# A change to a kernel

A Trainium2 kernel in raw Bass. Each change is traced through the code before it is run; then its result is given, and at the end why.

## The inputs

From the reference program:

~~~python
D_MODEL = 1024
BATCH = 1
SEQ = 256
DEPTH = 1
GRID_W = 64
CTX_LEN = 256
HEAD_DIM = 64
A_HEADS = 4
R_HEADS = 4
R_DK = 64
R_DV = 128
A_QK = A_HEADS * 2 * HEAD_DIM
A_V = A_HEADS * 2 * HEAD_DIM
R_QK = R_HEADS * R_DK
R_V = R_HEADS * R_DV
D_IN = 2 * A_QK + A_V + 2 * R_QK + 2 * R_V
D_MIX = A_V + R_V
Q_BLOCK = 128
RET_CHUNK = 128
ROPE_BASE = 10000.0
N_EXPERTS = 64
N_GROUPS = 8
TOPK_GROUPS = 4
TOP_K = 8
D_EXPERT = D_MODEL // 4
D_SHARED = D_MODEL // 4
ROUTED_SCALE = 2.5
MOE_BLOCK = 128
NORM_EPS = 1e-6
DEPTH_2 = 2
CHUNK = 64
N_EVEN = (DEPTH_2 + 1) // 2
N_ODD = DEPTH_2 // 2
DEEPNORM_ALPHA = (2.0 * DEPTH_2) ** 0.25
DEEPNORM_BETA = (8.0 * DEPTH_2) ** -0.25
D_FF = 2816
N_SUB = 3
LN_EPS = 1e-5
RMS_EPS = 1e-6
NEG_INF = -1e30
A_HEADS_2 = 8
A_HEAD_DIM = 64
A_WIDTH = A_HEADS_2 * A_HEAD_DIM
IDX_HEADS = 8
IDX_DIM = 64
TOPK_MAX = 256
SPARSE_Q_BLOCK = 32
B_HEADS = 4
B_HEAD_DIM = 128
B_WIDTH = B_HEADS * B_HEAD_DIM
CONV_K = 4
EVEN_IN = sum(EVEN_SIZES)
C_HEADS = 16
def setup_inputs(seed=0):
    out = dict(first_inputs(seed))
    for name, value in second_inputs(seed + 1).items():
        if name != "x":
            out[name + "_2"] = value
    return out
def setup_inputs(seed=0):
    import zlib
    import numpy as np
    out = dict(_drawn_inputs(seed))
    spreads = {}
    factors = {'lambda_k1': 8.0,
     'lambda_q2': 8.0,
     'mod_b_2': 3.779,
     'gdn_a_log_2': 8.0,
     'gdn_dt_bias_2': 2.959,
     'gdn_norm_g_2': 8.0,
     'mla_q_norm_g_2': 8.0,
     'mla_kv_norm_g_2': 8.0}
    for name, (base, spread) in spreads.items():
        noise = np.random.default_rng([zlib.crc32(name.encode()), seed]).standard_normal(out[name].shape)
        drawn = base * np.exp(spread * noise) if base else spread * noise
        out[name] = __import__('jax').numpy.asarray(drawn.astype(out[name].dtype))
    for name, factor in factors.items():
        out[name] = (out[name] * factor).astype(out[name].dtype)
    return out
~~~

## The kernel

This version passes the check below. Parts that the changes do not touch are left out, as marked.

~~~python
import math
from contextlib import ExitStack
import numpy as np
import concourse.bass as bass
from concourse import mybir
P = 128
D = 1024
KT = D // P
T = 256
TT = T // P
HALF = 256
N_EXP = 64
# ... lines 13 to 22 left out
C_QK = 96
# ... lines 24 to 36 left out
CAP = 64
N_BASE = N_EXP // 2
N_OVER = 16
N_PAIRS = N_BASE + N_OVER
N_BLOCKS = 2 * N_OVER
CELLS = 5
IN_FLIGHT = 2
PACED = CELLS
LOOKAHEAD = 4
NOWHERE = 1.0e6
FIRST_MODS = 12
DECAY_AT = (2, 4, 6)
# ... lines 49 to 55 stand in the diff
    base, over = list(range(2, N_BASE // 2)), list(range(N_BASE // 2, N_PAIRS // 2))
    while base or over:
        out += over[:1] + base[:2]
        over, base = over[1:], base[2:]
    return out
HYB_COLS = [0, 256, 512, 768, 1536, 1792, 1024, 1280, 2120, 2376, 2632, 2888, 3144, 3400, 3664, 3920]
PAIRS = pair_order()
CHUNKS = chunk_order()
PARAMS = {}
_at = 0
for _name, _n in [("norm1_g", 8), ("norm2_g", 8), ("final_g", 8), ("c", 8), ("c_ctx", 8), ("c2", 8),
# ... lines 67 to 72 left out
def shape_constants():
    p = np.arange(P)
    ident = np.eye(P, dtype=np.float32)
    ones = np.ones((P, P), np.float32)
    t = np.arange(T)
    inv = (np.float32(10000.0) ** (-np.arange(16, dtype=np.float32) / np.float32(16))).astype(np.float32)
    d = p % 64
    axis, half, f = d // 32, (d % 32) // 16, d % 16
    pos = np.where(axis[:, None] == 0, (t // 64)[None, :], (t % 64)[None, :]).astype(np.float32)
    ang = (pos * inv[f][:, None]).astype(np.float32).astype(np.float64)
    cos, sin = np.cos(ang).astype(np.float32), np.sin(ang).astype(np.float32)
    swap = np.zeros((P, P), np.float32)
# ... lines 85 to 89 left out
    always = np.concatenate([ident, ones, cos, sin, swap], axis=1)
    i = np.arange(T)[None, :]
    fwd, bwd = [], []
    for kt in range(2):
# ... lines 94 to 96 left out
    for kt in range(2):
# ... lines 98 to 102 left out
    dist = np.concatenate(fwd + bwd, axis=1).astype(np.float32)
    dirs = np.concatenate(mf + mb, axis=1).astype(np.float32)
# ... lines 105 to 110 left out
    chunk = np.concatenate(levels + [ii >= jj, ii > jj], axis=1).astype(np.float32)
    rot = np.zeros((P, C_QK + 1), np.float32)
    for q in range(16):
        rot[64 + 16 + q, 64 + q] = -1.0
        rot[64 + q, 64 + 16 + q] = 1.0
        rot[64 + q, C_QK] = inv[q]
        rot[80 + q, C_QK] = inv[q]
    heads = np.zeros((4, 4 * P), np.float32)
    for h in range(4):
        heads[h, h * P:(h + 1) * P] = 1.0
    tok = np.arange(T)
    before = np.concatenate([(kt * P + p)[:, None] < tok[None, :] for kt in range(2)], axis=1).astype(np.float32)
    wide = lambda row: np.broadcast_to(np.asarray(row, np.float32)[None, :], (P, len(row)))
    own = np.stack([8 * p, 8 * (P + p), p + 1, P + p + 1], axis=1).astype(np.float32)
    rows = np.zeros((P, P), np.float32)
# ... lines 126 to 132 stand in the diff
    ALU = mybir.AluOpType
    ACT = mybir.ActivationFunctionType
    AX = mybir.AxisListType.X
    ctx = ExitStack()
    with ctx:
        sems = {}
        def S(name):
            if name not in sems:
                sems[name] = ctx.enter_context(nc.semaphore(name))
            return sems[name]
# ... lines 143 to 153 left out
        GW = sb("expert_weight", [P, 2, T])
        RR = sb("rinv", [P, 2 * T])
        MEAN = sb("mean", [P, T])
        K0 = sb("always", [P, 896])
# ... lines 158 to 167 left out
        IDX = sb("moe_index", [P, N_PAIRS, 2], I32)
        EIDX = sb("moe_expert_rows", [P, N_BLOCKS], I32)
        WS = sb("moe_slot_weight", [P, N_PAIRS])
        PS = ctx.enter_context(nc.psum_tensor("ps", [P, 8, 512], F32))
        IDN, ONES = K0[:, 0:128], K0[:, 128:256]
# ... lines 173 to 193 left out
        uses = {}
        def take(name, bank, full=None, free=None):
# ... lines 196 to 213 left out
        def plan(name, bank, full=None, free=None):
            return settle(take(name, bank, full, free))
# ... lines 216 to 222 left out
        for n in range(8):
            load(A["ada_early"][n], SLOT, ("ada_slot_done", n // 2 + 1))
# ... lines 225 to 233 left out
        for n in range(12):
# ... lines 235 to 240 left out
            load(A["w_in"][n], SLOT, rel)
# ... lines 242 to 264 left out
                load(w[n], SLOT, u.full)
        plan_out("wout", A["w_out"])
        plan("ms_second", 0)
        plan("router", 1, free=("router_sigmoid", 1))
        for n in range(4):
            plan(f"h2t{n}", 3 + n)
        plan("sh_gate", 2, free=("hidden_ready", 1))
        plan("sh_up", 0, free=("hidden_ready", 1))
        plan("rank", 1)
        for n in range(4):
            plan(f"sh_y{n}", 3 + n, full=("units_down", 1))
# ... lines 276 to 281 stand in the diff
            plan(f"mx{i}b", 1)
            plan(f"mg{i}", 2 + i % 2)
# ... lines 284 to 289 stand in the diff
        OVER_AT = [i for i in range(N_PAIRS) if PAIRS[i] >= N_BASE]
        NEED = []
        for i in range(N_PAIRS + 1):
            if i in BASE_AT:
                NEED += [(BASE_AT.index(i), "up_a"), (BASE_AT.index(i), "up_b")]
            if i - 1 in BASE_AT:
                NEED.append((BASE_AT.index(i - 1), "down"))
        CELL = {part: n for n, part in enumerate(NEED)}
        def cell(q, part):
            b = 7 + 2 * ((CELL[q, part] + 1) % CELLS)
            return BIG[:, b:b + 2, :]
        def cell_read(n):
            q, part = NEED[n]
            return uses[f"my{BASE_AT[q]}b" if part == "down" else f"mg{BASE_AT[q]}"].full
# ... lines 304 to 310 stand in the diff
        ffns = 0
        def plan_units(tag, n, gate, up, down):
            nonlocal unit0, ffns
            q = Use()
            q.n, q.unit0, q.L0, q.sum0, q.down0 = n, unit0, len(loads), ffns * (n - 1 + FAST_CHUNKS), ffns * DOWN_CHUNKS
            q.turn0, q.made0 = 4 * ffns, ffns * (n - 1)
            for e in range(n):
                used = ("hidden_ready", unit0 + e + 1)
                a = 4 * (e % 2)
                if e == 0:
                    plan(f"{tag}_gate0", 0, free=used)
# ... lines 322 to 343 left out
        def plan_ffn(tag, l, s):
            plan_units(tag, FFN_UNITS, A["ffn_gate"][2 * l + s], A["ffn_up"][2 * l + s], A["ffn_down"][2 * l + s])
# ... lines 346 to 372 left out
        for n, kind in enumerate(hyb_slots):
# ... lines 374 to 376 left out
            load(A["hyb_in"][n], SLOT, u.full)
        def plan_attn(tag, heads):
            for h in range(heads):
# ... lines 380 to 418 left out
        plan_out("hout", A["hyb_w_out"])
# ... lines 420 to 425 left out
        for n, w in enumerate([256, 256, 160]):
            u = plan(f"ml{n}", n, free=("latent_copied", n + 1))
            load(A[f"mla_in{n}"], KT * w, u.full)
# ... lines 429 to 435 left out
        for n in range(4):
            load(A["mla_q_up"][n], 3 * 384, uses[f"mq{2 * n + 1}"].full)
# ... lines 438 to 443 left out
        for n in range(2):
            load(A["mla_kv_up"][n], 2 * 1024, uses[f"mv{2 * n + 1}"].full)
        plan_attn("mla", 16)
        plan_out("mout", A["mla_w_out"])
# ... lines 448 to 450 left out
        def wait(eng, pair):
            eng.wait_ge(S(pair[0]), pair[1])
        def slot_view(L, width, kt=KT):
# ... lines 454 to 468 left out
        EB = ar(7168, 4, T)
        SD = AXS.rearrange("p (s k) t -> p s k t", s=2)
        ATTM = HID[:, :, :, :].rearrange("p a b t -> p (a b) t")
        RETM = U_IN[:, 4:8, :]
        MSQ = ar(13568, KT, T)
        SEL4 = ar(17664, 4, P)
        DIST = SQ[:, :, :].rearrange("p (a k) t -> p a k t", a=2)
        ADROW = [buf[0:2, a].rearrange("p b t -> p (b t)") for buf in (SIL, HID) for a in range(2)]
        ROWS = ar(0, 2, 8, D)
        H2T = SQ[:, :, :].rearrange("p (t a) n -> p t (a n)", t=2)
# ... lines 479 to 484 stand in the diff
        SH_UP = BIG[:, 2:4, :].rearrange("p a n -> p (a n)").rearrange("p (k g n) -> p k g n", k=KT, g=2)
        SH_DOWN = BIG[:, 4, :].rearrange("p (k n) -> p k n", k=2)
        C_ROW = AACC[:, :, :].rearrange("p a n -> p (a n)")
        C2_EARLY = SIL[:, :, :, :].rearrange("p a b t -> p (a b t)")
        P1 = MEAN[:, 0:4 * N_PAIRS].rearrange("p (l t b) -> p l t b", t=2, b=2)
        DW = K0[:, 256:256 + 12 * N_PAIRS].rearrange("p (l t b c) -> p l t b c", t=2, b=2, c=3)
        OH = [GW[:, :, :].rearrange("p a t -> p (a t)").rearrange("p (q s) -> p q s", s=CAP),
              BC[:, :].rearrange("p (q s) -> p q s", s=CAP)]
        BEFORE = GW
        C_SLOT, C_ROW0, C_TOK, C_J64, C_J = MC[:, 0:64], MC[:, 64:66], MC[:, 66:68], MC[:, 68:100], MC[:, 100:132]
# ... lines 495 to 497 left out
        TAB = PS[:, 7, 0:6 * N_PAIRS].rearrange("p (l c) -> p l c", c=6)
# ... lines 499 to 532 left out
        VV = ar(10752, 2, D)
# ... lines 534 to 588 left out
        y_of = lambda kt: PS[:, 4 + kt // 2, (kt % 2) * T:(kt % 2 + 1) * T]
        pi32 = float(np.float32(math.pi))
# ... lines 591 to 594 left out
        def _(sp):
            for s in range(2):
                sp.dma_start(XS[:, s].rearrange("p k t -> p (k t)"), A["streams"][s]).then_inc(S("streams_in"), 16)
            sp.dma_start(K0[:, :], A["k_always"][:, :]).then_inc(S("always_in"), 16)
            def fetch(L):
                view, n = loads[L]
                if L >= SLOTS:
                    wait(sp, released[L - SLOTS])
                sp.dma_start(WR[:, L % SLOTS, 0:n], view).then_inc(S(f"weights_in{L % SLOTS}"), 16)
# ... lines 604 to 608 left out
            def shared(name, dst, slots):
                for slot in slots:
                    wait(sp, released[18 + slot])
                sp.dma_start(dst, A[name]).then_inc(S(f"{name}_in"), 16)
            def base(q, part, *free):
                n = CELL[q, part]
                if n >= CELLS:
                    wait(sp, cell_read(n - CELLS))
                for f in free:
                    wait(sp, f)
                if n >= PACED:
                    wait(sp, cell_in(n - IN_FLIGHT))
                if part == "down":
                    src = A["exp_down"][2 * q * P:(2 * q + 2) * P, :].rearrange("(e p) n -> p e n", e=2)
                else:
                    expert = 2 * q + (part == "up_b")
                    src = A["exp_up"][expert * P:(expert + 1) * P, :].rearrange("p (a n) -> p a n", a=2)
                sp.dma_start(cell(q, part), src).then_inc(S(cell_in(n)[0]), 16)
            shared("shared_up", BIG[:, 2:4, :].rearrange("p a n -> p (a n)"), (0, 1))
            base(0, "up_a", uses["do3"].full, ("ret_weights", 4))
            base(0, "up_b", uses["ro3"].full)
            base(1, "up_a", ("mix_ready", 1))
            base(1, "up_b")
            shared("shared_down", BIG[:, 4, :], (2,))
            base(0, "down", released[23])
            for n in range(4):
                wait(sp, uses[f"h2t{n}"].free)
            for tt in range(TT):
                sp.dma_start(h2_rows[tt * P:(tt + 1) * P, :], H2T[:, tt, :]).then_inc(S("h2_stored"), 16)
# ... lines 638 to 655 stand in the diff
            fetch_all(ph["ffn1"].L0, FFN_LOADS)
            fetch_all(ph["ffn2"].L0, FFN_LOADS)
            fetch_all(L_MLA, 3)
            fetch_all(L_QUP, 4)
            fetch_all(L_KVUP, 2)
            fetch_all(out_loads["mout"], 4)
            fetch_all(ph["ffn3"].L0, FFN_LOADS)
            for n in range(4):
                sp.wait_ge(S("result_ready"), 2 * n + 2)
                sp.dma_start(out[:, 2 * n:2 * n + 2, :], X[:, 2 * n:2 * n + 2, :]).then_inc(S("out_stored"), 16)
            sp.wait_ge(S("out_stored"), 16 * 4)
        @block.tensor
        def _(pe):
# ... lines 669 to 671 left out
            def open_bank(name):
                u = uses[name]
                if u.prev is not None:
                    wait(pe, u.prev.free)
                return PS[:, u.bank]
            def full(ins, name):
                ins.then_inc(S(uses[name].full[0]), 1)
# ... lines 679 to 696 left out
            for q in range(16):
                if q % 4 == 0:
                    pe.wait_ge(S("ada_row_copied"), q // 4 + 1)
                last = nc.tensor.transpose(b[:, 2 * q:2 * q + 2], ADROW[q // 4][:, (q % 4) * P:(q % 4 + 1) * P],
                                           IDN[0:2, 0:2])
# ... lines 702 to 744 left out
            def diff_scores(u):
# ... lines 746 to 748 left out
                for m in range(2):
                    b = PS[:, uses[f"ds{u}a"].bank + m]
                    full(mm(b[:, :], DQ[64 * m:64 * m + 64, h, qt * P:(qt + 1) * P], DK[64 * m:64 * m + 64, h, :],
                            start=True, stop=True), f"ds{u}" + "ab"[m])
# ... lines 753 to 759 left out
            def diff_turn(u):
                pe.wait_ge(S("diff_weights"), u + 1)
                b = open_bank(f"dt{u}")
                for kb in range(4):
                    last = nc.tensor.transpose(b[:, kb * P:(kb + 1) * P], PR[:, u % 2, 0, kb * P:(kb + 1) * P], IDN)
                full(last, f"dt{u}")
            def ret_scores(h):
# ... lines 767 to 769 left out
                for m in range(2):
# ... lines 771 to 775 left out
                    full(last, f"rs{h}" + "ab"[m])
# ... lines 777 to 860 left out
            for kt in range(KT):
# ... lines 862 to 864 left out
                for tt in range(TT):
# ... lines 866 to 868 left out
            for n in range(4):
                b = open_bank(f"h2t{n}")
                tt, half = n // 2, n % 2
                for q in range(4):
                    last = nc.tensor.transpose(b[:, q * P:(q + 1) * P], U_IN[:, 4 * half + q, tt * P:(tt + 1) * P], IDN)
# ... lines 874 to 887 left out
            for kt in range(TT):
# ... lines 889 to 898 left out
            def table(k):
                pe.wait_ge(S("onehot"), k + 1)
                for a in range(2):
                    lp = 2 * CHUNKS[k] + a
                    for tt in range(TT):
                        last = mm(TAB[:, lp, :], OH[k % 2][:, 4 * a + 2 * tt:4 * a + 2 * tt + 2, :],
# ... lines 905 to 911 left out
            for q, src in enumerate((ROUTE_G, ROUTE_D)):
                for tt in range(TT):
                    last = nc.tensor.transpose(b[0:N_EXP, q * T + tt * P:q * T + (tt + 1) * P], src[:, tt, :], IDN)
            full(last, "ov_a")
            b = open_bank("ov_b")
            for tt in range(TT):
                nc.tensor.transpose(b[0:N_EXP, tt * P:(tt + 1) * P], ROUTE_W[:, tt, :], IDN)
            for q, src in enumerate((OV_BEG, OV_END)):
                last = nc.tensor.transpose(b[0:N_EXP, T + q * P:T + (q + 1) * P], src, IDN)
            full(last, "ov_b")
            pe.wait_ge(S("routed"), CHOSEN)
            for q in range(3):
                for tt in range(TT):
                    mm(OVP[:, q, tt, :], OV_T[:, q, tt * P:(tt + 1) * P], OV_SEL, start=True, stop=True)
            full(mm(OVE, C_EROW, OV_SEL, start=True, stop=True), "ov_p")
            def gather_in(i):
                bs = [open_bank(f"mx{i}{x}") for x in "ab"]
                pe.wait_ge(S(f"rows_in{i % LOOKAHEAD}"), 16 * (i // LOOKAHEAD + 1))
                for k in range(KT):
                    last = nc.tensor.transpose(bs[k // 4][:, (k % 4) * P:(k % 4 + 1) * P], XG[i % LOOKAHEAD][:, k * P:(k + 1) * P], IDN)
                    if k % 4 == 3:
                        full(last, f"mx{i}{'ab'[k // 4]}")
            def gate_up(i):
                b = open_bank(f"mg{i}")
                for x in "ab":
# ... lines 937 to 952 left out
            def hidden_turn(i):
# ... lines 954 to 956 left out
                for m in range(2):
                    last = nc.tensor.transpose(b[:, m * P:(m + 1) * P], h[:, m, :], IDN)
                full(last, f"mh{i}")
            def down(i):
                bs = [open_bank(f"my{i}{y}") for y in "ab"]
# ... lines 962 to 971 left out
                for y in range(2):
# ... lines 973 to 976 left out
                    full(last, f"my{i}{'ab'[y]}")
            gather_in(0)
            for i in range(N_PAIRS):
                gate_up(i)
                if i:
                    hidden_turn(i - 1)
                if i + 1 < N_PAIRS:
                    gather_in(i + 1)
                if i:
                    down(i - 1)
                for k in (2 + 2 * i, 3 + 2 * i):
                    if k < len(CHUNKS):
                        if k % 2 == 0:
# ... lines 990 to 1007 stand in the diff
            def fast(banks, w, sums, turned, src, k0, half, sums_at, first=True, last=True):
                x, y = (PS[:, b, :] for b in banks)
                at = lambda z, r: z[:, r * P:(r + 1) * P]
                block = lambda i, j: w[:, j * half:(j + 1) * half, i * P:(i + 1) * P]
                tok = lambda j, t: src[:, k0 + j * half:k0 + (j + 1) * half, t * P:(t + 1) * P]
                terms = [(at(x, 0), block(0, 0), tok(0, 0)), (at(y, 0), block(0, 1), tok(1, 0)),
                         (at(y, 2), block(1, 1), turned[:, 3]), (at(x, 1), sums[:, 0], turned[:, 0]),
                         (at(x, 3), sums[:, 1], turned[:, 1]), (at(x, 2), sums[:, 2], turned[:, 2]),
                         (at(y, 1), sums[:, 3], tok(1, 1))]
                for n, (dst, a, b) in enumerate(terms):
# ... lines 1018 to 1023 left out
            def units(tag, phase, norm):
# ... lines 1025 to 1048 left out
                def down(p, c):
# ... lines 1050 to 1065 left out
                    else:
                        for kt in range(DOWN_KT[c]):
                            for m in range(2):
                                ins = mm(y_of(6 + m), w[:, kt, m * P:(m + 1) * P], HIDA[:, k0 + kt, :],
# ... lines 1070 to 1101 left out
            def indexer():
# ... lines 1103 to 1108 left out
                for tt in range(TT):
# ... lines 1110 to 1115 left out
                for n in range(8):
                    r = slice(64 * (n % 2), 64 * (n % 2) + 64)
                    b = open_bank(f"ix{n}")
                    for qt in range(TT):
# ... lines 1120 to 1155 left out
            def scores_of(tag, score):
                def scores(h):
                    b = open_bank(f"{tag}_s{h}")
                    for qt in range(TT):
# ... lines 1160 to 1163 left out
            def attention(tag, heads, scores, value, probs, att, beside=None, begun=False):
                k0 = {"dsa": 0, "mla": 8}[tag]
                def product(h):
# ... lines 1167 to 1170 left out
                    for kb in range(TT):
                        last = mm(o[:, (h % 2) * T:(h % 2 + 1) * T], value(h // 2, kb), att[:, h % 2, kb, :],
                                  start=kb == 0, stop=kb == TT - 1)
# ... lines 1174 to 1180 left out
                for h in range(heads):
                    if h + 2 < heads:
# ... lines 1183 to 1185 left out
                    for kb in range(TT):
                        for qt in range(TT):
                            last = nc.tensor.transpose(b[:, kb * T + qt * P:kb * T + (qt + 1) * P],
                                                       probs[:, h % 2, qt, kb * P:(kb + 1) * P], IDN)
# ... lines 1190 to 1194 left out
                product(heads - 1)
# ... lines 1196 to 1214 left out
            for n in range(2, BZ_AT):
                if n == 6:
                    indexer()
                if n == BZ_AT - 1:
# ... lines 1219 to 1222 left out
                    for tt in range(TT):
                        mm(b[0:4, tt * P:(tt + 1) * P], s_g[:, 4 * tt:4 * tt + 4], incl_, start=True, stop=True)
                    for tt in range(TT):
                        last = nc.tensor.transpose(b[0:4, T + tt * P:T + (tt + 1) * P], s_beta[:, 4 * tt:4 * tt + 4], IDN)
# ... lines 1227 to 1233 left out
            for tt in range(TT):
                last = nc.tensor.transpose(b[:, 4 * tt:4 * tt + 4], GRW[:, tt * P:(tt + 1) * P], IDN[0:4, 0:4])
# ... lines 1236 to 1250 left out
            def values_turned(n):
                b = open_bank(f"gd_v{n}")
                for m in range(4):
                    h, tt = 2 * n + m // 2, m % 2
                    last = nc.tensor.transpose(b[:, m * P:(m + 1) * P], QKV[:, 8 + h, tt * P:(tt + 1) * P], IDN)
                full(last, f"gd_v{n}")
            def keys_turned():
                b = open_bank("gd_k0")
                for h in range(4):
                    last = nc.tensor.transpose(b[:, h * P:(h + 1) * P], QKV[:, 4 + h, 0:P], IDN)
                full(last, "gd_k0")
            for n in range(2):
                pe.wait_ge(S("inv_masked"), n + 1)
                b = open_bank(f"gx0_{n}")
                for m in range(4):
                    last = nc.tensor.transpose(b[:, m * P:(m + 1) * P], GOFF[:, 4 * n + m, :], IDN)
# ... lines 1267 to 1378 left out
            for n in range(2):
# ... lines 1380 to 1390 left out
                for tt in range(TT):
# ... lines 1392 to 1409 left out
        def _(act):
# ... lines 1411 to 1413 left out
            def full(name):
                wait(act, uses[name].full)
                return PS[:, uses[name].bank]
            def freed(ins, name):
                ins.then_inc(S(uses[name].free[0]), 1)
            act.dma_start(COLS[:, :], A["cols"]).then_inc(S("cols_in"), 16)
# ... lines 1420 to 1433 left out
            act.dma_start(SQ[:, :, :].rearrange("p a t -> p (a t)"), A["k_dist"][:, :]).then_inc(S("router_in"), 16)
            act.dma_start(RW[:, :, :].rearrange("p k n -> p (k n)"), A["router"]).then_inc(S("router_in"), 16)
            act.dma_start(BEFORE[:, :, :].rearrange("p a n -> p (a n)"), A["k_before"][:, :]).then_inc(S("router_in"), 16)
            act.dma_start(MC[:, :], A["k_moe"][:, :]).then_inc(S("router_in"), 16)
# ... lines 1438 to 1463 left out
            def diff_exp(u):
# ... lines 1465 to 1467 left out
                for m in range(2):
                    b = full(f"ds{u}" + "ab"[m])
# ... lines 1470 to 1538 left out
            def y_copy(i):
                b = full(f"my{i}a")
                if i == 2:
                    act.wait_ge(S("h2_stored"), 32)
                if i >= 4:
                    act.wait_ge(S(f"y_out{i % 4}"), 16 * (i // 4))
                freed(go(YB[i % 4][:, 0:512], b, ACT.Copy), f"my{i}a")
            xt_copy(0)
            for i in range(N_PAIRS):
                silu(i)
                if i + 1 < N_PAIRS:
# ... lines 1550 to 1552 left out
            y_copy(N_PAIRS - 1)
# ... lines 1554 to 1592 left out
            def exps_of(tag, logits, probs):
                def exps(h):
# ... lines 1595 to 1597 left out
                    for qt in range(TT):
# ... lines 1599 to 1636 left out
            def attention(tag, heads, exps, att, beside=None, begun=False):
# ... lines 1638 to 1646 left out
                for h in range(heads):
# ... lines 1648 to 1654 left out
                    if h + 2 < heads:
# ... lines 1656 to 1660 left out
                pair_out(heads // 2 - 1)
# ... lines 1662 to 1718 left out
            for n in range(2):
# ... lines 1720 to 1724 left out
                for tt in range(TT):
# ... lines 1726 to 1732 left out
        def _(pool):
            def spread(dst, src, name):
                pool.dma_start(dst, src.to_broadcast([P] + list(src.shape[1:]))).then_inc(S(name), 16)
            pool.dma_start(SM[:, 0:80], A["spread_small"]).then_inc(S("spread_in"), 16)
            pool.dma_start(BC[:, 0:256], A["spread_lambda"]).then_inc(S("spread_in"), 16)
            pool.dma_start(POSC[:, :], A["position_cols"]).then_inc(S("spread_in"), 16)
            spread(POSI[:, :], A["positions_2"][0:1, :], "spread_in")
            pool.wait_ge(S("ada_slot_done"), 3)
            spread(C_ROW, A["c_row"], "c_row_in")
            def mod_load(key, src):
                slot, k = mod_at[key]
                if k:
                    pool.wait_ge(S(f"mod_used{slot}"), k)
                pool.dma_start(MR[:, slot, :], src).then_inc(S(f"mod_in{slot}"), 16)
            for a in range(ADA_LATE):
                mod_load(("ada", a), A["ada_late"][a])
                if a == 1:
                    pool.wait_ge(S("h_ready"), 2)
                    pool.dma_start(DIRS[:, :, :, :].rearrange("p a b t -> p (a b t)"), A["k_dirs"][:, :]).then_inc(
                        S("dirs_in"), 16)
# ... lines 1753 to 1758 stand in the diff
                if i < LOOKAHEAD:
                    pool.wait_ge(S("h2_stored"), 32)
                    wait(pool, uses["ov_b" if i < 2 else "sh_up"].full)
                else:
                    wait(pool, uses[f"mx{i - LOOKAHEAD}b"].full)
                nc.gpsimd.indirect_dma_start(XG[i % LOOKAHEAD], None, h2_rows[:, :],
                                             bass.IndirectOffsetOnAxis(ap=IDX[:, lp, 1:2], axis=0),
                                             bounds_check=T - 1, oob_is_err=False).then_inc(S(f"rows_in{i % LOOKAHEAD}"), 16)
            def overflow(k, kind):
                dst, w = (OVER_UP, A["exp_up"]) if kind == "up" else (OVER_DOWN, A["exp_down"])
# ... lines 1769 to 1773 left out
                        for slot in (3, 4):
                            wait(pool, released[18 + slot])
                else:
                    o = OVER_AT[k - 1]
                    wait(pool, uses[f"mg{o}" if kind == "up" else f"my{o}b"].full)
                for e in range(2):
                    nc.gpsimd.indirect_dma_start(dst[e], None, w,
                                                 bass.IndirectOffsetOnAxis(ap=EIDX[:, 2 * k + e:2 * k + e + 1], axis=0),
                                                 bounds_check=N_EXP * P - 1, oob_is_err=False).then_inc(
                        S(f"over_{kind}"), 16)
# ... lines 1784 to 1789 stand in the diff
            def mod_loads(tag, a0=0, z=None):
                l, j0, n = MODS[tag]
                for a in range(a0, z or n):
                    mod_load((tag, a), A["mod_w"][l, j0 + a])
            for i in range(LOOKAHEAD):
                gather(i)
            up_turn = {0: 0}
            down_turn = {1: 0}
            for k in range(1, N_OVER):
                up_turn[OVER_AT[k - 1] + 1] = k
                down_turn[OVER_AT[k - 1] + 2] = k
            for i in range(N_PAIRS):
                if i + LOOKAHEAD < N_PAIRS:
                    gather(i + LOOKAHEAD)
                if i in up_turn:
# ... lines 1805 to 1813 stand in the diff
            mod_loads("hyb", 0, 2)
            pool.wait_ge(S("u_ready"), 5)
            nc.gpsimd.memset(CIN[:, :, 0:3], 0.0).then_inc(S("pads_zero"), 1)
            pool.dma_start(IKW[:, :, :].rearrange("p k n -> p (k n)"), A["hyb_ikw"]).then_inc(S("tables_in"), 16)
            pool.dma_start(KCH, A["k_chunk"].rearrange("p (a n) -> p a n", a=9)).then_inc(S("tables_in"), 16)
            pool.dma_start(HSEL[0:4], A["k_heads"].rearrange("p (a n) -> p a n", a=4)).then_inc(S("tables_in"), 16)
            mod_loads("hyb", 2)
            pool.wait_ge(S("u_ready"), 12)
            for tag in ("ffn1", "ffn1_end", "ffn2", "ffn2_end"):
                mod_loads(tag)
            pool.wait_ge(S("u_ready"), 17)
            pool.dma_start(KROT, A["k_rot"][:, :]).then_inc(S("rot_in"), 16)
            mod_loads("mla")
        @block.vector
        def _(dve):
# ... lines 1829 to 1837 left out
            def full(name):
                wait(dve, uses[name].full)
                return PS[:, uses[name].bank]
            def freed(ins, name):
                tell(ins, *uses[name].free)
# ... lines 1843 to 1846 left out
            def ts_(out_, a, s1, op0, s2=None, op1=None):
                if op1 is None:
                    return V.tensor_scalar(out_, a, s1, None, op0)
                return V.tensor_scalar(out_, a, s1, s2, op0, op1)
            def stt(out_, a, s1, b, op0, op1):
                return V.scalar_tensor_tensor(out=out_, in0=a, scalar=s1, in1=b, op0=op0, op1=op1)
# ... lines 1853 to 1866 left out
            def log1p_exp(k):
# ... lines 1868 to 1873 left out
                for c in (15, 13, 11, 9, 7, 5, 3):
                    link(stt(t(5), t(5), 1.0 / c, t(4), AD, M))
                link(stt(t(6), t(5), 1.0, t(3), AD, M))
# ... lines 1877 to 1885 left out
            freed(ts_(RR[:, :], b, 1.0 / D, M, NORM_EPS, AD), "ms_first")
# ... lines 1887 to 1895 left out
            link(stt(MODE[:, 8:16, :], MODE[:, 8:16, :], 1.0, g, AD, M))
# ... lines 1897 to 1903 left out
            tell(stt(s_logg, t(6), -2.0, t(0), M, AD), "logg", 1)
# ... lines 1905 to 1959 left out
            def diff_weigh(u):
# ... lines 1961 to 1965 left out
                tell(stt(PR[:, u % 2, 0, :], PR[:, u % 2, 0, :], s_r[:, k:k + 1], PR[:, u % 2, 1, :], M, AD),
# ... lines 1967 to 1975 left out
            def ret_weigh(h):
# ... lines 1977 to 1980 left out
                tell(stt(flat, PS[:, b0:b0 + 2, :].rearrange("p a n -> p (a n)"), 0.125, flat, M, M), "ret_weights", h + 1)
# ... lines 1982 to 1990 left out
            link(V.tensor_copy(SEL4[0:4], IDN[0:4, 0:4].unsqueeze(2).to_broadcast([4, 4, P])))
# ... lines 1992 to 2021 left out
            for n in range(2):
                b = full(f"ha{n}")
                ins = stt(MIX[:, 2 * n:2 * n + 2, :].rearrange("p a t -> p (a t)"), ATTM[:, 2 * n:2 * n + 2].rearrange("p a t -> p (a t)"),
# ... lines 2025 to 2029 left out
            link(stt(RG, RETM, col("ret_g"), RG, M, M))
# ... lines 2031 to 2042 left out
            def add_products(tag, gate, base, dst):
                for kt in range(KT):
                    if kt % 2 == 0:
                        full(f"{tag}{kt // 2}")
                    ins = stt(dst[:, kt, :], y_of(kt), gate[:, kt:kt + 1], base[:, kt, :], M, AD)
                    if kt % 2:
                        freed(ins, f"{tag}{kt // 2}")
            link(stt(sc2, MODA[:, 16:24], 1.0, col("norm2_g", 0, 8), AD, M))
            add_products("wout", MODA[:, 0:8], X, X)
            def rms(name, eps):
                b = full(name)
                freed(ts_(RR[:, 0:T], b[:, 0:T], 1.0 / D, M, eps, AD), name)
# ... lines 2055 to 2069 left out
            for tt in range(TT):
                V.tensor_copy(DW[:, :, tt, :, 1], C_TOK[:, tt:tt + 1].unsqueeze(1).to_broadcast([P, N_PAIRS, 2]))
            for tt in range(TT):
# ... lines 2073 to 2077 left out
            for tt in range(TT):
# ... lines 2079 to 2084 left out
            for tt in range(TT):
# ... lines 2086 to 2094 left out
            for tt in range(TT):
# ... lines 2096 to 2098 left out
            for tt in range(TT):
# ... lines 2100 to 2102 left out
            for tt in range(TT):
# ... lines 2104 to 2111 left out
            for tt in range(TT):
                ins = stt(P1[:, 0:N_BASE, tt, :], by_pair(pos)[:, :, tt], 1.0, by_pair(ROUTE_X)[:, :, tt], AD, M)
            link(ins)
            def onehot(k):
                if k >= 2:
                    dve.wait_ge(S("table_full"), k - 1)
                lp = 2 * CHUNKS[k]
                want = P1[:, lp:lp + 2].rearrange("p l t b -> p (l t b)").unsqueeze(2).to_broadcast([P, 8, CAP])
                tt_(OH[k % 2], want, over(C_SLOT, 8), ALU.is_equal).then_inc(S("onehot"), 1)
            def post(k):
                dve.wait_ge(S("table_full"), 2 * (k // 2) + 2)
                lps = slice(2 * CHUNKS[k], 2 * CHUNKS[k] + 2)
                away = s_tmp[:, 4 * (k % 2):4 * (k % 2) + 4].rearrange("p (l c) -> p l c", c=2)
                for b in range(2):
                    r = slice(64 * b, 64 * b + 64)
                    got = TAB[r, lps, 3 * b:3 * b + 3]
                    V.tensor_copy(WS[r, lps], got[:, :, 2])
                    ins = ts_(away[r], got[:, :, 0:2], 0.5, ALU.is_lt, NOWHERE, M)
# ... lines 2130 to 2136 stand in the diff
            count = b[:, 128:192]
            link(ts_(OV_N, count, 64.0, ALU.is_gt))
            for c in (128.0, 192.0):
                ins = stt(OV_N, count, c, OV_N, ALU.is_gt, AD)
                if c == 128.0:
                    link(ins)
            freed(ins, "rank")
            link(V.tensor_tensor_scan(OV_END, ONES[:, 0:N_EXP], OV_N, 0.0, M, AD))
            link(tt_(OV_BEG, OV_END, OV_N, SU))
            link(ts_(OV_OFF, OV_BEG, 64.0, M, -64.0, AD))
            link(tt_(ROUTE_G, ROUTE_X, over(OV_OFF, 2), M))
            for tt in range(TT):
# ... lines 2149 to 2155 left out
            tell(stt(OV_SEL, C_J[0:N_EXP], OV_LO, OV_TMP, ALU.is_ge, M), "routed", CHOSEN)
            for kt in range(KT):
                b = full(f"sh_y{kt // 2}")
                ins = stt(X[:, kt, :], b[:, (kt % 2) * T:(kt % 2 + 1) * T], MODA[:, 24 + kt:25 + kt], X[:, kt, :], M, AD)
# ... lines 2160 to 2162 left out
            for tt in range(TT):
# ... lines 2164 to 2168 left out
            link(stt(EIDX[:, :], OVE, -0.75, s_tmp[:, 8:40], AD, AD))
# ... lines 2170 to 2176 left out
            def gated(i):
                dve.wait_ge(S("silu_done"), i + 1)
                b = PS[:, uses[f"mg{i}"].bank]
                done(stt(HID[:, i % 2, 0, :], SIL[:, i % 2, 0, :], WS[:, PAIRS[i]:PAIRS[i] + 1], b[:, HALF:2 * HALF], M, M),
# ... lines 2181 to 2184 left out
            def y_copy(i):
                b = full(f"my{i}b")
                if i == 2:
                    dve.wait_ge(S("h2_stored"), 32)
                if i >= 4:
                    dve.wait_ge(S(f"y_out{i % 4}"), 16 * (i // 4))
                done(V.tensor_copy(YB[i % 4][:, 512:1024], b), f"my{i}b")
            xt_copy(0)
            for i in range(N_PAIRS):
                for k in (2 * i, 2 * i + 1):
                    if i and k < len(CHUNKS):
                        post(k)
                for k in (2 * i + 2, 2 * i + 3):
                    if k < len(CHUNKS):
                        onehot(k)
                if i:
                    ht_copy(i - 1)
                gated(i)
                if i + 1 < N_PAIRS:
                    xt_copy(i + 1)
# ... lines 2205 to 2210 stand in the diff
                block = lambda i, j: w[..., j * half:(j + 1) * half, i * P:(i + 1) * P]
                link(tt_(dst(0), block(1, 0), block(1, 1), AD))
                link(tt_(dst(1), dst(0), block(0, 0), SU))
                tt_(dst(2), block(0, 0), block(1, 0), SU)
                return tt_(dst(3), block(0, 1), dst(1), SU)
            def slot_in(L):
                dve.wait_ge(S(f"weights_in{L % SLOTS}"), 16 * (L // SLOTS + 1))
            def up_weight_sums(tag, e):
                q = ph[tag]
                L = q.L0 + 2 * e
# ... lines 2221 to 2312 left out
            for k in range(0, 8, 2):
                wait(dve, back_in(0, k))
                if k == 0:
                    link(tt_(ROWS[:, 0, 0, :], ROWS[:, 0, 0, :], ROWS[:, 0, 1, :], AD))
                else:
                    link(tt_(ROWS[:, 0, k, :], ROWS[:, 0, k, :], ROWS[:, 0, k + 1, :], AD))
                    link(tt_(ROWS[:, 0, 0, :], ROWS[:, 0, 0, :], ROWS[:, 0, k, :], AD))
# ... lines 2320 to 2355 left out
            def layer_norm(k, tag, ytag):
# ... lines 2357 to 2361 left out
                def product(kt):
                    y = HID[:, 0, kt % 2, :] if ffn and kt < 6 else y_of(kt)
                    return stt(AXS[:, kt, :], y, g1c[:, kt:kt + 1], AXS[:, kt, :], M, AD)
# ... lines 2365 to 2400 left out
                freed(ts_(MEAN[:, :], b[:, 0:T], -1.0 / D, M), f"{tag}_sum")
                link(tt_(RR[:, T:2 * T], MEAN[:, :], MEAN[:, :], M))
                b = full(f"{tag}_sq")
                freed(stt(RR[:, 0:T], b[:, 0:T], 1.0 / D, RR[:, T:2 * T], M, SU), f"{tag}_sq")
# ... lines 2405 to 2427 left out
            def visible(dst):
                for qt in range(TT):
# ... lines 2430 to 2434 left out
            link(ts_(IWAB[:, :, 0:8], IWAB[:, :, 0:8], float(np.float32(IDX_HEADS ** -0.5)), M))
            for n in range(8):
                dve.wait_ge(S("relu_done"), n + 1)
                for qt in range(TT):
# ... lines 2439 to 2441 left out
                    else:
                        ins = stt(SCORE[:, qt, :], r, IWAB[:, qt, n:n + 1], SCORE[:, qt, :], M, AD)
# ... lines 2444 to 2449 left out
            for qt in range(TT):
# ... lines 2451 to 2455 left out
                link(stt(NM[:, qt, :], WORK, -2e38, VIS[:, qt, :], ALU.is_le, M))
            link(ts_(NM, NM, -NEG, M, NEG, AD))
            for qt in range(TT):
# ... lines 2459 to 2468 left out
            link(stt(s_g, t(6), 2.0, s_kd, M, AD))
# ... lines 2470 to 2472 left out
            tell(stt(gv, gv, -1.0, over(s_nega, 2), M, M), "gates", 1)
# ... lines 2474 to 2484 left out
            def alibi(lg, b, h):
                return stt(lg, flat(DISTP), -float(np.float32(2.0 ** (-(h + 1)))), b, M, AD)
            dsa_soft = soft_of("dsa", LOG, alibi)
            for c in range(12):
# ... lines 2489 to 2496 left out
                for k in range(1, 4):
                    ins = stt(QKV[:, c, :], CIN[:, c, k:k + T], col("conv", 12 * k + c), QKV[:, c, :], M, AD)
# ... lines 2499 to 2502 left out
            def delta_beside(h):
# ... lines 2504 to 2530 left out
                if h in (5, 6):
                    for n in range(2 * h - 10, 2 * h - 8):
                        b = full(f"l2s{n}")
                        x = flat(QKV[:, 2 * n:2 * n + 2, :])
                        freed(stt(x, x, float(np.float32(P ** -0.5)), b, M, M) if n < 2 else tt_(x, x, b, M), f"l2s{n}")
            def attention(tag, heads, soft, probs, beside=None, begun=False):
# ... lines 2537 to 2540 left out
                for h in range(heads):
# ... lines 2542 to 2546 left out
                    if h + 2 < heads:
# ... lines 2548 to 2564 left out
            eye = over(IDN, 4)
# ... lines 2566 to 2619 left out
            link(stt(BZ, OT, col("gdn_g"), BZ, M, M))
# ... lines 2621 to 2640 left out
            c3 = float(np.float32(2 * math.pi - c1 - c2))
            link(ts_(NN, ANG, float(np.float32(1 / (2 * math.pi))), M, magic, AD))
            link(ts_(NN, NN, -magic, AD))
            for c in (c1, c2, c3):
                link(stt(ANG, NN, -c, ANG, M, AD))
# ... lines 2646 to 2648 left out
            tell(ts_(MCOS[R96], NN, -1.0, M, float(np.float32(math.pi / 2)), AD), "angles", 1)
# ... lines 2650 to 2656 left out
            for kt in range(3):
                link(stt(CQ[:, kt, :], CQ[:, kt, :], col("q_g", kt), MTMP[:, 0:T], M, M))
            for kt in range(2):
                ins = stt(CKV[:, kt, :], CKV[:, kt, :], col("kv_g", kt), MTMP[:, T:2 * T], M, M)
# ... lines 2661 to 2676 left out
            attention("mla", 16, soft_of("mla", MLOG, lambda lg, b, h: stt(lg, b, float(np.float32(C_QK ** -0.5)), flat(MNM), M, AD)),
# ... lines 2678 to 2694 left out
def layouts(inputs):
# ... lines 2696 to 2707 left out
    out["position_cols"] = g["positions_2"][0].reshape(TT, P).T
    out["c_row"] = g["c"].reshape(1, D)
    out["c2_row"] = g["c_2"].reshape(1, D)
    ada = g["ada_w"][0]
    out["ada_early"] = tiles(ada[:, 0:2 * D], HALF)
    out["ada_late"] = dot_tiles(ada[:, 2 * D:])
# ... lines 2714 to 2723 left out
    out["shared_down"] = by_rows(g["shared_w2"][0], np.arange(D))
# ... lines 2725 to 2741 left out
def kernel(**inputs):
# ... lines 2743 to 2750 left out
    out = nc.dram_tensor("out", (P, KT, T), mybir.dt.float32, kind="ExternalOutput").ap()
    h2_rows = nc.dram_tensor("h2_rows", (T, D), mybir.dt.float32, kind="Internal").ap()
    moe_rows = nc.dram_tensor("moe_rows", (8 * T, D), mybir.dt.float32, kind="Internal").ap()
    build(nc, aps, out, h2_rows, moe_rows)
    r = run_bass_kernel_spmd(nc, [arrays], core_ids=[0])
    return r.results[0]["out"].transpose(2, 1, 0).reshape(1, T, D)
~~~

## The check

Each version is built for the chip and then run in the instruction-level simulator with its race detector on. The run must end, and the outputs must be finite and agree with the reference within bounds. A version can fail by a data race, a semaphore race, a deadlock, NaN or inf, wrong values, a read of memory that it has not written, or a refusal by the build. The simulator fills memory that was never written with NaN and refuses most reads of bytes that still belong to an earlier tile.

## Change 1, to the kernel above

~~~diff
--- before.py
+++ after.py
@@ -49,7 +49,7 @@
 SILU_AT = {10: (0,), 11: (1,), 12: (2, 3), 13: (4, 5)}
 def pair_order():
     base, over = iter(range(N_BASE)), iter(range(N_BASE, N_PAIRS))
-    kinds = "bbbb" + "obb" * 12 + "ob" * 4
+    kinds = "bbbbb" + "obb" * 11 + "ob" * 4 + "bo"
     return [next(base) if k == "b" else next(over) for k in kinds]
 def chunk_order():
     out = [0, 1]
@@ -126,7 +126,8 @@
     rows[0:N_EXP] = p[0:N_EXP, None] * P + p[None, :] + 1
     moe = np.concatenate([wide(np.arange(1, CAP + 1)), own, wide(CAP * np.arange(N_BLOCKS)), wide(np.arange(N_BLOCKS)),
                           rows], axis=1).astype(np.float32)
-    return {"k_before": before, "k_moe": moe, "k_heads": heads, "k_always": always, "k_dist": dist, "k_dirs": dirs, "k_chunk": chunk, "k_rot": rot}
+    return {"k_before": before, "k_moe": moe, "k_heads": heads, "k_always": always, "k_dist": dist, "k_dirs": dirs, "k_chunk": chunk, "k_rot": rot,
+            "k_zero": np.zeros((P, 4 * D), np.float32)}
 def build(nc, A, out, h2_rows, moe_rows):
     F32 = mybir.dt.float32
     I32 = mybir.dt.int32
@@ -276,6 +277,7 @@
         plan("ov_a", 0)
         plan("ov_b", 1)
         plan("ov_p", 7, free=("posted", 3))
+        N_SENT = N_PAIRS - 2
         plan("moe_tab", 7, full=("table_full", len(CHUNKS)), free=("posted", len(CHUNKS)))
         for i in range(N_PAIRS):
             plan(f"mx{i}a", 0)
@@ -284,6 +286,7 @@
             plan(f"mh{i}", 4)
             plan(f"my{i}a", 5)
             plan(f"my{i}b", 6)
+        plan("moe_sel", 0)
         for n in range(4):
             plan(f"moe_r{n}", 4 + n, free=("x_ready", 2) if n == 3 else None)
         BASE_AT = [i for i in range(N_PAIRS) if PAIRS[i] < N_BASE]
@@ -304,7 +307,7 @@
         def cell_in(n):
             return (f"cell_in{n % CELLS}", 16 * (n // CELLS + 1))
         def back_in(tt, k):
-            return (f"back_in{4 * tt + k // 2}", 16)
+            return (f"back_in{2 * tt + k // 4}", 16)
         posts_needed = {lp: CHUNKS.index(lp // 2) + 1 for lp in range(N_PAIRS)}
         ph = {}
         unit0 = 1
@@ -479,6 +482,7 @@
         halves = lambda x: [x[:, 4 * b:4 * b + 4, :].rearrange("p a n -> p (a n)") for b in range(2)]
         XG = halves(AXS) + halves(U_IN)
         XGT = [MIX[:, 4 * b:4 * b + 4, :].rearrange("p a (c n) -> p a c n", c=2) for b in range(2)]
+        SLOT_OF = XG[(N_PAIRS - 3) % LOOKAHEAD][:, 0:2 * T]
         YB = [MR[:, 0, 0:D], MR[:, 0, D:2 * D]] + halves(SQ)
         OVER_UP = [BIG[:, 1 + 2 * e:3 + 2 * e, :].rearrange("p a n -> p (a n)") for e in range(2)]
         OVER_DOWN = [BIG[:, 5 + e, :] for e in range(2)]
@@ -638,18 +642,19 @@
             for q, part in NEED[CELLS:]:
                 base(q, part)
             first_units = ph["ffn0"].L0
+            for b in range(4):
+                sp.wait_ge(S(f"y_out{b}"), 16 * len(range(b, N_SENT, 4)))
+            wait(sp, uses[f"my{N_SENT}b"].full)
+            back = moe_rows.rearrange("(t p k) n -> t p k n", t=2, p=P)
+            for k in range(0, 8, 4):
+                for tt in (1, 0):
+                    sp.dma_start(ROWS[:, tt, k:k + 4, :], back[tt, :, k:k + 4, :]).then_inc(S(back_in(tt, k)[0]), 16)
             for slot in range(SLOTS):
                 o = OVER_AT[-1]
                 last = uses[f"mg{o}"].full if slot < 3 else uses[f"my{o}b"].full if slot < 5 else cell_read(
                     max(n for n in range(len(NEED)) if n % CELLS == 4))
                 wait(sp, last)
                 fetch(first_units + slot)
-            for b in range(4):
-                sp.wait_ge(S(f"y_out{b}"), 16 * N_PAIRS // 4)
-            back = moe_rows.rearrange("(t p k) n -> t p k n", t=2, p=P)
-            for k in range(0, 8, 2):
-                for tt in (1, 0):
-                    sp.dma_start(ROWS[:, tt, k:k + 2, :], back[tt, :, k:k + 2, :]).then_inc(S(back_in(tt, k)[0]), 16)
             fetch_all(first_units + SLOTS, FFN_LOADS - SLOTS)
             fetch_all(L_HYB, 16)
             fetch_all(out_loads["hout"], 4)
@@ -990,18 +995,32 @@
                             pe.wait_ge(S("posted"), k)
                         table(k)
             hidden_turn(N_PAIRS - 1)
+            b = open_bank("moe_sel")
+            for j in range(2):
+                hot = OH[j]
+                for tt in range(TT):
+                    last = nc.tensor.transpose(b[:, (2 * j + tt) * P:(2 * j + tt + 1) * P],
+                                               hot[:, 4 + 2 * tt:6 + 2 * tt, :].rearrange("p a s -> p (a s)"), IDN)
+            full(last, "moe_sel")
             down(N_PAIRS - 1)
             for n in range(4):
                 open_bank(f"moe_r{n}")
+            wait(pe, uses["moe_sel"].free)
+            for x in "ab":
+                wait(pe, uses[f"my{N_PAIRS - 1}{x}"].free)
+            for kt in range(KT):
+                for j in range(2):
+                    mm(y_of(kt), YB[(N_SENT + j) % 4][:, kt * P:(kt + 1) * P], SLOT_OF[:, j * T:(j + 1) * T],
+                       start=kt % 2 == 0 and j == 0, stop=False)
             for k in range(0, 8, 2):
                 wait(pe, back_in(1, k))
                 for k in (k, k + 1):
                     for kt in range(KT):
                         mm(y_of(kt)[:, P:2 * P], ROWS[:, 1, k, kt * P:(kt + 1) * P], IDN,
-                           start=k == 0 and kt % 2 == 0, stop=k == 7 and kt % 2 == 1)
+                           start=False, stop=False)
             pe.wait_ge(S("routed"), ADDED)
             for kt in range(KT):
-                last = nc.tensor.transpose(y_of(kt)[:, 0:P], ROWS[:, 0, 0, kt * P:(kt + 1) * P], IDN)
+                last = mm(y_of(kt)[:, 0:P], ROWS[:, 0, 0, kt * P:(kt + 1) * P], IDN, start=False, stop=kt % 2 == 1)
                 if kt % 2:
                     full(last, f"moe_r{kt // 2}")
             squares_sum("ms_third", 6)
@@ -1753,6 +1772,9 @@
                     spread(C2_EARLY, A["c2_row"], "dirs_in")
             for m in range(FIRST_MODS):
                 mod_load(("first", m), A["mod_w"][0, m])
+            rows4 = moe_rows.rearrange("(q p r) n -> q p (r n)", q=4, r=4)
+            for q in range(4):
+                pool.dma_start(rows4[q], A["k_zero"]).then_inc(S("rows_zero"), 16)
             def gather(i):
                 lp = PAIRS[i]
                 pool.wait_ge(S("posted"), posts_needed[lp])
@@ -1784,6 +1806,8 @@
             def scatter(i):
                 wait(pool, uses[f"my{i}a"].free)
                 wait(pool, uses[f"my{i}b"].free)
+                if i == 0:
+                    pool.wait_ge(S("rows_zero"), 64)
                 nc.gpsimd.indirect_dma_start(moe_rows[:, :], bass.IndirectOffsetOnAxis(ap=IDX[:, PAIRS[i], 0:1], axis=0),
                                              YB[i % 4], None, bounds_check=8 * T - 1, oob_is_err=False).then_inc(
                     S(f"y_out{i % 4}"), 16)
@@ -1805,9 +1829,8 @@
                     overflow(up_turn[i], "up")
                 if i in down_turn:
                     overflow(down_turn[i], "down")
-                if i:
+                if 0 < i <= N_SENT:
                     scatter(i - 1)
-            scatter(N_PAIRS - 1)
             pool.wait_ge(S("x_ready"), 2)
             mod_loads("ffn0")
             mod_loads("ffn0_end")
@@ -2130,7 +2153,11 @@
                 link(ins)
                 for b in range(2):
                     r = slice(64 * b, 64 * b + 64)
-                    ins = stt(IDX[r, lps, :], TAB[r, lps, 3 * b:3 * b + 2], -0.75, away[r], AD, AD)
+                    if k < len(CHUNKS) - 2:
+                        ins = stt(IDX[r, lps, :], TAB[r, lps, 3 * b:3 * b + 2], -0.75, away[r], AD, AD)
+                    else:
+                        stt(IDX[r, lps, 0:1], TAB[r, lps, 3 * b:3 * b + 1], -0.75, away[r, :, 0:1], AD, AD)
+                        ins = ts_(IDX[r, lps, 1:2], TAB[r, lps, 3 * b + 1:3 * b + 2], -0.75, AD, 0.0, ALU.max)
                 tell(ins, "posted", k + 1)
             onehot(0)
             onehot(1)
@@ -2205,6 +2232,8 @@
                 if i:
                     y_copy(i - 1)
             ht_copy(N_PAIRS - 1)
+            b = full("moe_sel")
+            freed(V.tensor_copy(SLOT_OF, b), "moe_sel")
             y_copy(N_PAIRS - 1)
             def weight_sums(w, dst):
                 half = w.shape[-2] // 2
~~~

### Trace

**Step 1, the hunks in order.**
- `kinds` in `pair_order` becomes 5 b, 11 obb, 4 ob, then "bo".
- A constant `k_zero`, (128, 4096), is added.
- `N_SENT = 46` is added.
- `moe_sel` is planned on bank 0, after the pair loop and before the `moe_r` uses.
- `back_in` goes from 8 to 4 semaphores.
- `SLOT_OF` is `XG[1][:, 0:512]`.
- On SP, the `ROWS` loads move ahead of the six first fetches, take four rows each, and get new waits.
- On PE, four transposes go into bank 0, 16 matmuls seed banks 4..7, and the later matmuls accumulate.
- On Pool, four zero DMAs fill `moe_rows`, `rows_zero` is waited at 64, and scatters 46 and 47 disappear.
- On DVE, index column 1 of the last two chunks is clamped at 0, and `moe_sel` is copied out.

**Step 2, pair order.** b counts 5+22+4+1 = 32 and o counts 11+4+1 = 16, 48 in all. Overs sit at 5, 8, ..., 35, 38, 40, 42, 44, 47. So `PAIRS[46]` = 31 and `PAIRS[47]` = 47. `chunk_order` gives 0, 1, 16, 2, 3, 17, ..., 22, 14, 15, 23, which is 24 entries. Index 22 is chunk 15 (lp 30, 31) and index 23 is chunk 23 (lp 46, 47). Both unsent pairs have a=1 and sit in `OH[0]` and `OH[1]`, as the columns `4 + 2 * tt` require.

**Step 3, can the new order deadlock?** The first over pair moves from 4 to 5, chunk index 2, posted in DVE iteration 1. Pair 4 needs chunk 2, index 3, also iteration 1. PE `gather_in(4)` comes in iteration 3. The last post is in iteration 11. `up_turn` ends at 45 and `down_turn` at 46, both inside the loop; they wait for mg44 and my44b, which PE produces without needing anything later from Pool. The opening cells (up 0, up 1, down 0) match `NEED[0:5]`. No cycle appears.

**Step 4, zero fill.** 2048 rows = 4·128·4, so `rows4[q]` is [128, 4096], equal to `k_zero`. Four DMAs add 64, and scatter 0 waits for 64, the full total. The Trainium skill's DMA page says only the full count shows that data landed; this wait is the full count, ahead of every scatter on Pool. SP reads back after `y_out`, which follows. Rows of the unsent pairs then read as 0.

**Step 5, scatter counts.** Scatters 0..45 are issued (`0 < i <= 46`). `len(range(b, 46, 4))` is 12, 12, 11, 11, giving 192, 192, 176, 176. `y_copy(46)` waits `y_out2` >= 176, from scatters 2..42, 11 of them. `y_copy(47)` waits `y_out3` >= 176, from 3..43. Both are reachable. The values rest in `YB[2]` and `YB[3]`, the halves of SQ, which no later scatter touches.

**Step 6, moved ROWS loads: what do they overwrite?** `ROWS = ar(0, 2, 8, D)` is 16384 floats. The definition of `ar` is left out; the slot numbers suggest that it lies in the upper part of `BIG`, over the cells. The last base pair is index 46. Its up cells are read by `gate_up(46)` and its down cell by `down(46)`; the wait `my46b.full` follows both in PE order. Pair 47 is an overflow pair and uses `BIG[:, 1:7]`. If ROWS is in the cells, 7 upward, it does not reach those. The six fetches keep their waits: slots 0..2 on mg47, 3..4 on my47b, slot 5 on its cell. The removed waits on scatters 46 and 47 guarded their rows in `moe_rows`, which are no longer sent.

**Step 7, back_in.** DVE `back_in(0, k)` for k = 0, 2, 4, 6 gives semaphores 0, 0, 1, 1. PE `back_in(1, k)` gives 2, 2, 3, 3. SP issues k = 0 and 4 for both tt, one DMA per semaphore, 16 each. The four-row views match in shape.

**Step 8, empty slots.** The readers now multiply YB rows by zeros, so are those rows finite? The clamp gives max(0-0.75, 0) = 0 for an empty slot and p+0.25 for a used one, which converts to p. The gather thus fills all 128 rows of both XG buffers. `WS` is 0 there, so HID is 0. Column 0 keeps `NOWHERE`, so lp 30 and lp 46, still scattered, drop their empty slots. An absent overflow block leaves `OVER_UP` and `OVER_DOWN` with older weights. `BIG[:, 2:5]` held shared weights; `BIG[:, 1]` before any overflow load is not printed. With at least one overflow block it is written. This is a residual NaN risk. The split into `stt` and `ts_` writes disjoint columns; both operands are [64, 2, 1], with one PSUM tensor each.

**Step 9, moe_sel.** `hot[:, 4+2tt:6+2tt, :]` flattens to 128 columns in slot order 64b+s, the same operand as `table` used, so slots agree with YB partitions. PE had waited for `onehot` 24 in `table(23)`. Whether anything omitted rewrites GW or BC afterwards cannot be seen. Four transposes fill 512 columns, exactly a bank. `open_bank` waits for mx47a's release.

**Step 10, SLOT_OF bytes and order.** `XG[1]` last served gather 45, transposed by PE long before `moe_sel` is full; 46 and 47 use `XG[2]` and `XG[3]`. DVE: `ht_copy(47)`, wait moe_sel, copy, `y_copy(47)`. PE: `hidden_turn(47)`, moe_sel, `down(47)`. Neither waits in reverse. PE then waits for moe_sel.free and both my47 releases, and pair 46's copies precede those in each engine's FIFO.

**Step 11, accumulation.** In bank 4+kt//2, even kt with j=0 starts and clears the bank's bits, as the skill's PSUM page describes for `first_mm`. Columns 0:256 get overwritten, then j=1 adds. Odd kt finds clear bits in 256:512, overwrites, then adds. `ROWS[:, 1, k]` adds into the P:2P halves. The final identity `mm` adds into 0:P with start=False, replacing a transpose that would have overwritten. Odd kt closes each bank. Shapes: lhsT [slots, 128 d], rhs [slots, 256 tokens], output [128, 256]. Banks 4..7 have been released by `open_bank`, bank 7 through posted 24.

**Step 12, later writers.** `mod_loads("ffn0")` still waits for x_ready 2 and touches MR, not YB[2] or YB[3]. SQ is presumably rewritten from the new X, which needs `moe_r` full, behind all seeding matmuls. Writers of AXS in the omitted DVE lines cannot be checked.

**Step 13, weighing.** No printed line gives a failure. The riskiest new access is the early `ROWS` load over the cells, closed by `wait(sp, uses[f"my{N_SENT}b"].full)` if the arena is as inferred. Next are the finite-YB requirement, closed by the clamp with zero `WS`, and unseen reuse of GW, BC or AXS. The forecast is a pass.

Verdict before the run: it passes the check (chance of passing: 77 in 100).

### Result

The version passed the check.

## Why change 1 passed

A near version produced NaN or inf:

~~~text
NonfiniteError: moe_rows has 37888 nan elements, 14.453125%
~~~

From that version to this one:

~~~diff
--- before.py
+++ after.py
@@ -127,5 +127,6 @@
     moe = np.concatenate([wide(np.arange(1, CAP + 1)), own, wide(CAP * np.arange(N_BLOCKS)), wide(np.arange(N_BLOCKS)),
                           rows], axis=1).astype(np.float32)
-    return {"k_before": before, "k_moe": moe, "k_heads": heads, "k_always": always, "k_dist": dist, "k_dirs": dirs, "k_chunk": chunk, "k_rot": rot}
+    return {"k_before": before, "k_moe": moe, "k_heads": heads, "k_always": always, "k_dist": dist, "k_dirs": dirs, "k_chunk": chunk, "k_rot": rot,
+            "k_zero": np.zeros((P, 4 * D), np.float32)}
 def build(nc, A, out, h2_rows, moe_rows):
     F32 = mybir.dt.float32
@@ -307,5 +308,5 @@
             return (f"cell_in{n % CELLS}", 16 * (n // CELLS + 1))
         def back_in(tt, k):
-            return (f"back_in{4 * tt + k // 2}", 16)
+            return (f"back_in{2 * tt + k // 4}", 16)
         posts_needed = {lp: CHUNKS.index(lp // 2) + 1 for lp in range(N_PAIRS)}
         ph = {}
@@ -646,7 +647,7 @@
             wait(sp, uses[f"my{N_SENT}b"].full)
             back = moe_rows.rearrange("(t p k) n -> t p k n", t=2, p=P)
-            for k in range(0, 8, 2):
+            for k in range(0, 8, 4):
                 for tt in (1, 0):
-                    sp.dma_start(ROWS[:, tt, k:k + 2, :], back[tt, :, k:k + 2, :]).then_inc(S(back_in(tt, k)[0]), 16)
+                    sp.dma_start(ROWS[:, tt, k:k + 4, :], back[tt, :, k:k + 4, :]).then_inc(S(back_in(tt, k)[0]), 16)
             for slot in range(SLOTS):
                 o = OVER_AT[-1]
@@ -1772,4 +1773,7 @@
             for m in range(FIRST_MODS):
                 mod_load(("first", m), A["mod_w"][0, m])
+            rows4 = moe_rows.rearrange("(q p r) n -> q p (r n)", q=4, r=4)
+            for q in range(4):
+                pool.dma_start(rows4[q], A["k_zero"]).then_inc(S("rows_zero"), 16)
             def gather(i):
                 lp = PAIRS[i]
@@ -1803,4 +1807,6 @@
                 wait(pool, uses[f"my{i}a"].free)
                 wait(pool, uses[f"my{i}b"].free)
+                if i == 0:
+                    pool.wait_ge(S("rows_zero"), 64)
                 nc.gpsimd.indirect_dma_start(moe_rows[:, :], bass.IndirectOffsetOnAxis(ap=IDX[:, PAIRS[i], 0:1], axis=0),
                                              YB[i % 4], None, bounds_check=8 * T - 1, oob_is_err=False).then_inc(
~~~

Scatters 46 and 47 are gone (`if 0 < i <= N_SENT:`), yet the read-back still loads all 2048 rows of `moe_rows`, including those that the two unsent pairs would have written. Those pairs now reach the sum through `moe_sel` and the `YB` matmuls, so their DRAM rows must hold zero.

The lines that keep this right are `pool.dma_start(rows4[q], A["k_zero"])`, four DMAs of 512 rows each, and `pool.wait_ge(S("rows_zero"), 64)` before scatter 0. A skill page gives the ordering rule: DMAs are not ordered with one another, and only the full count shows that the data landed. 4 x 16 = 64 is that count.

The near version has neither line. By its percentage, its message counts 37888 / 0.14453125 = 262144 elements, which is one of its loads: 128 x 2 x 1024. 37888 / 1024 = 37 whole rows were NaN, the simulator's fill for unwritten memory. The message names only `moe_rows`; that the 37 rows belong to the unsent pairs is likely, from the code. The change from two to four rows per load and to four `back_in` semaphores only regroups the reads. On a chip, stale DRAM would likely be added to the result; not run.

The trace in hindsight. The forecast was right. Step 4 decided it: 2048 rows zeroed, a wait at the full 64, and "Rows of the unsent pairs then read as 0". Step 13 ranked the early `ROWS` load first, but for the cells that it overwrites, not for unwritten rows of `moe_rows`, although the near version failed there. Step 6 rested on the omitted `ar` and `SLOTS`, step 9 on unseen writers of `GW` and `BC`, step 12 on unseen writers of `AXS`. The pass settles these, and step 8's doubt about `BIG[:, 1]`, only for the checked inputs in the simulator; no run on a chip is shown, and the page does not say whether the checked inputs use any overflow block.

To carry over. When a change drops some scatters into a DRAM buffer that is still read back whole, check that the rows no longer written get a defined value, and that the fill's full semaphore count is waited for before the first remaining scatter.
